# A change to a kernel

A Trainium2 kernel in Tile. Each change is traced through the code before it is run; then its result is given, and at the end why.

## The inputs

From the reference program:

~~~python
D_MODEL = 1024
BATCH = 1
SEQ = 1024
DEPTH = 1
GRID_W = 64
CTX_LEN = 256
N_DIR = 2
N_BRANCH = 2
EPS = 1e-6
LRU_WIDTH = 1024
LRU_HEADS = 16
LRU_HEAD_DIM = LRU_WIDTH // LRU_HEADS
LRU_CONV = 4
LRU_C = 8.0
SSD_INNER = 2 * D_MODEL
SSD_HEAD_DIM = 64
SSD_HEADS = SSD_INNER // SSD_HEAD_DIM
SSD_GROUPS = 4
SSD_STATE = 128
SSD_CONV = 4
SSD_CHUNK = 128
SSD_CONV_DIM = SSD_INNER + 2 * SSD_GROUPS * SSD_STATE
FFN_DIM = 2816
FFN_CONV = 3
IN_SIZES = (LRU_WIDTH, LRU_WIDTH, SSD_INNER, SSD_CONV_DIM, N_DIR * SSD_HEADS, N_BRANCH * D_MODEL)
IN_DIM = 2 * LRU_WIDTH + SSD_INNER + SSD_CONV_DIM + N_DIR * SSD_HEADS + N_BRANCH * D_MODEL
kernel_name = "hybrid_rglru_ssd_convffn_dit"
~~~

The reference program's inputs, by name, type and shape:

~~~text
x: float32 [1, 1024, 1024]
c: float32 [1, 1024]
ctx: float32 [1, 256, 1024]
c_ctx: float32 [1024]
ada_w: float32 [1, 1024, 6144]
ada_b: float32 [1, 6144]
norm_mix_w: float32 [1, 1024]
norm_ffn_w: float32 [1, 1024]
w_in: float32 [1, 1024, 9280]
lru_conv_w: float32 [1, 4, 1024]
lru_conv_b: float32 [1, 1024]
lru_wa: float32 [1, 2, 16, 64, 64]
lru_ba: float32 [1, 2, 1024]
lru_wx: float32 [1, 2, 16, 64, 64]
lru_bx: float32 [1, 2, 1024]
lru_lambda: float32 [1, 2, 1024]
lru_proj: float32 [1, 1024, 1024]
ssd_conv_w: float32 [1, 4, 3072]
ssd_conv_b: float32 [1, 3072]
ssd_dt_bias: float32 [1, 2, 32]
ssd_a_log: float32 [1, 2, 32]
ssd_d: float32 [1, 32]
ssd_norm_w: float32 [1, 2048]
ssd_proj: float32 [1, 2048, 1024]
w_out: float32 [1, 1024, 1024]
ffn_w_up: float32 [1, 1024, 5632]
ffn_conv_w: float32 [1, 3, 3, 2816]
ffn_conv_b: float32 [1, 2816]
ffn_w_down: float32 [1, 2816, 1024]
final_norm_w: float32 [1024]
~~~

## The kernel

This version passes the check below. Parts that the changes do not touch are left out, as marked.

~~~python
from contextlib import nullcontext
import numpy as np
import concourse.bass as bass
import concourse.tile as tile
from concourse import mybir
F32 = mybir.dt.float32
F32R = mybir.dt.float32r
AF = mybir.ActivationFunctionType
ALU = mybir.AluOpType
PSUM = bass.MemoryType.PSUM
DRAM = bass.MemoryType.DRAM
P = 128
D = 1024
T = 1024
TX = 256
KD = D // P
H = T // 2
NC = T // P
LRU_TILES = 8
XS_TILES = 16
GROUPS = 4
HEADS = 32
NF = 22
EPS = 1e-6
MIX_TILES = 72
M_LX, M_LG, M_Z, M_XS, M_B, M_C, M_GT = 0, 8, 16, 32, 48, 52, 56
VEC_LAYOUT = [
    ("norm_mix_w", 8), ("norm_ffn_w", 8), ("final_norm_w", 8), ("ada_b", 48),
    ("lru_conv_w", 32), ("lru_conv_b", 8), ("lru_ba", 16), ("lru_bx", 16), ("lru_lambda", 16),
    ("ssd_conv_w", 96), ("ssd_conv_b", 24), ("ssd_d", 16), ("ssd_norm_w", 16),
    ("ffn_conv_w", 198), ("ffn_conv_b", 22), ("cc", 16), ("dt_bias", 1), ("a_log", 1),
]
VOFF = {}
# ... lines 34 to 37 left out
NV = _n
class Builder:
    def __init__(self, nc, tc, A):
        self.nc, self.tc, self.A = nc, tc, A
        self.uid = 0
        self.wslot = 0
        self.groom = False
        self.turn = False
        self.wx = None
        self.pinned = False
        self.st = getattr(nc, self.STORE)
    STORE = "sync"
    def nm(self, s):
        self.uid += 1
        return f"{s}_{self.uid}"
    BUFS = {"L": 10, "adaw": 8, "raw": 2, "cacc": 4, "csg": 2, "row": 1, "xdg": 4}
    def t(self, pool, cols, tag, dt=F32, parts=P):
        shape = [parts] + (list(cols) if isinstance(cols, (list, tuple)) else [cols])
        kw = {"bufs": self.BUFS[tag]} if tag in self.BUFS else {}
        return pool.tile(shape, dt, tag=tag, name=self.nm(tag), **kw)
    def v(self, name, j=0, n=1, parts=P):
        o = VOFF[name] + j
        return self.vec[:parts, o : o + n]
    def dram(self, shape, tag):
        return self.dpool.tile(shape, F32, tag=tag, name=self.nm(tag))
    def wload(self, src, n=1024, kn=8):
        nc = self.nc
        with self.prio():
            raw = self.t(self.wp, n, "raw")
            nc.sync.dma_start(raw, src)
            self.wslot = (self.wslot + 1) % (3 if self.wx is not None else 2)
            pool = self.wx if self.wslot >= 2 else self.wp
            hi = self.t(pool, n, f"whi{self.wslot}", F32R)
            lo = self.t(pool, n, f"wlo{self.wslot}", F32R)
            self.split(raw, hi, lo)
        return hi.rearrange("p (k m) -> p k m", k=kn), lo.rearrange("p (k m) -> p k m", k=kn)
    HP = True
    def prio(self):
        return self.tc.high_priority() if self.HP else nullcontext()
    DRAIN = True
    LDRAIN = False
    def drain(self):
        return self.tc.high_priority() if self.DRAIN else nullcontext()
    def queue_weights(self, order, ahead):
        self.worder, self.wnext, self.wahead, self.wready = order, 0, ahead, {}
    def take(self, key):
        i = self.worder.index(key)
        while self.wnext < min(i + 1 + self.wahead, len(self.worder)):
            k = self.worder[self.wnext]
            self.wready[k] = self.wload(self.A["wdt"] if k[0] == "dt" else self.A["w1"][k[1]])
            self.wnext += 1
        return self.wready.pop(key)
    def dense(self, ps, w, xh, xl, spans, kn=8):
        for _ in self.gdense(ps, w, xh, xl, spans, kn):
            pass
    def gdense(self, ps, w, xh, xl, spans, kn=8, xo=0):
        nc = self.nc
        hi, lo = w
        for k in range(kn):
            for i, (a, b) in enumerate(((hi, xh), (hi, xl), (lo, xh))):
                for (s, e) in spans:
                    o = ps[s // H] if isinstance(ps, list) else ps[:, s:e]
                    nc.tensor.matmul(o, a[:, k, :], b[k][:, xo + s : xo + e],
                                     start=(k == 0 and i == 0), stop=(k == kn - 1 and i == 2))
            yield
    def halves(self):
        self.turn = not self.turn
        if self.turn:
            ps = self.t(self.psD, T, "d")
            return [ps[:, :H], ps[:, H:]]
        return [self.t(self.psS, H, "s") for _ in range(2)]
    @staticmethod
    def weave(main, side, ratio):
        acc = 0.0
        nm = ns = 0
        for _ in main:
            nm += 1
            acc += ratio
            while acc >= 1.0 and side is not None:
                acc -= 1.0
                if next(side, "end") == "end":
                    side = None
                else:
                    ns += 1
        if side is not None:
            for _ in side:
                ns += 1
        return nm, ns
    def stt(self, out, in0, s, in1, op0=ALU.mult, op1=ALU.add):
        self.pin(self.nc.vector.scalar_tensor_tensor(out, in0, s, in1, op0=op0, op1=op1))
    def tt(self, out, a, b, op=ALU.mult):
        return self.pin(self.nc.vector.tensor_tensor(out, a, b, op=op))
    def act(self, out, in_, f, **kw):
        return self.pin(self.nc.scalar.activation(out, in_, f, **kw))
    def split(self, x, hi, lo):
        self.act(hi, x, AF.Copy)
        self.tt(lo, x, hi.bitcast(F32), op=ALU.subtract)
    def conv1d(self, acc, ps, L, wname, bname, j, nt):
        w = [self.v(wname, tap * nt + j) for tap in range(4)]
        self.act(acc[:, :L], ps[:, :L], AF.Identity, bias=self.v(bname, j), scale=w[2])
        self.stt(acc[:, 1:L], ps[:, 0 : L - 1], w[1], acc[:, 1:L])
        self.stt(acc[:, 2:L], ps[:, 0 : L - 2], w[0], acc[:, 2:L])
        self.stt(acc[:, 0 : L - 1], ps[:, 1:L], w[3], acc[:, 0 : L - 1])
    def rsqrt(self, pool, ps, n, inv, tag):
        nc = self.nc
        v = self.t(pool, n, tag + "v")
        a = self.t(pool, n, tag + "a")
        r = self.t(pool, n, tag + "r")
        nc.vector.tensor_scalar(v, ps, inv, EPS, op0=ALU.mult, op1=ALU.add)
        self.act(a, v, AF.Sqrt)
        nc.vector.reciprocal(r, a)
        self.tt(a, r, r)
        self.tt(a, a, v)
        nc.vector.tensor_scalar(a, a, -0.5, 1.5, op0=ALU.mult, op1=ALU.add)
        self.tt(r, r, a)
        return r
    def token_rs(self, pool, parts, n, inv, tag, ps=None):
        nc = self.nc
        nch = n // P
        if ps is None:
            ps = self.t(self.psS, nch, "s")
        for c in range(nch):
            for i, q in enumerate(parts):
                nc.tensor.matmul(ps[:, c : c + 1], q[:, c * P : (c + 1) * P], self.ones[:, 0:1],
                                 start=(i == 0), stop=(i == len(parts) - 1))
        return self.rsqrt(pool, ps[:, :nch], nch, inv, tag)
    def spread(self, pool, r, out, tag):
        nc = self.nc
        for c in range(r.shape[1]):
            dg = self.t(pool, P, tag + "dg")
            nc.vector.tensor_scalar(dg, self.ident, r[:, c : c + 1], None, op0=ALU.mult)
            nc.tensor.matmul(out[:, c * P : (c + 1) * P], self.ones, dg, start=True, stop=True)
    def log1p01(self, e, d, s, q):
        nc = self.nc
        nc.vector.tensor_scalar_add(d, e, 2.0)
        nc.vector.reciprocal(s, d)
        self.tt(s, s, e)
        self.tt(d, s, s)
        nc.vector.tensor_scalar_mul(q, d, 2.0 / 15.0)
        for k in range(6, 0, -1):
            self.stt(q, q, 2.0 / (2 * k + 1), d, op0=ALU.add, op1=ALU.mult)
        self.stt(q, q, 2.0, s, op0=ALU.add, op1=ALU.mult)
        return q
    def dt_chain(self, get, x, L, chunk):
        nc = self.nc
        nch = L // chunk
        e = get("e")
        self.stt(e, x, -1.0, x, op0=ALU.mult, op1=ALU.min)
        self.act(e, e, AF.Exp)
        q = self.log1p01(e, get("d"), get("s"), get("q"))
        yield
        self.stt(x, x, 0.0, q, op0=ALU.max, op1=ALU.add)
        nc.vector.tensor_scalar(e, x, self.a_neg, None, op0=ALU.mult)
        yield
        cs = get("d")
# ... lines 193 to 196 left out
        nc.gpsimd.memset(rmv[64:128, :, chunk - 1 : chunk], 0.0)
        nc.vector.tensor_tensor_scan(cs[0:64, :], rm[0:64, :], e[0:64, :], 0.0, op0=ALU.mult, op1=ALU.add)
        nc.vector.tensor_tensor_scan(cs[64:128, ::-1], rm[64:128, ::-1], e[64:128, ::-1], 0.0,
                                     op0=ALU.mult, op1=ALU.add)
        yield
        end = self.t(self.cpool, nch, "dtend")
        csv = cs.rearrange("p (c q) -> p c q", q=chunk)
        nc.vector.tensor_copy(end[0:64, :], csv[0:64, :, chunk - 1])
# ... lines 205 to 207 left out
        for (p0, ev) in ((0, end[0:64, :]), (64, end[64:128, ::-1])):
            self.tt(wv[p0 : p0 + 64], ev.unsqueeze(2).to_broadcast([64, nch, chunk]), csv[p0 : p0 + 64], op=ALU.subtract)
        self.act(w, w, AF.Exp)
        self.tt(w, w, x)
        self.dt_out = (cs, w, end)
    def to_tokens(self, src, nch, dst, halves, scale=1.0):
        nc = self.nc
        ps = self.t(self.psS, [nch, P], "s")
        for c in range(nch):
            nc.tensor.transpose(ps[:, c, :], src[:, c * P : (c + 1) * P], self.ident)
        for d in range(2):
            for hf in range(halves):
                o = d * 64 + hf * 32
                self.act(dst[:, hf * nch : (hf + 1) * nch, :, 2 * d : 2 * d + 2],
                         ps[:, :, o : o + 32].rearrange("p c (j h) -> p c j h", h=2), AF.Copy, scale=scale)
    def setup(self, cpool):
        nc, A = self.nc, self.A
        self.cpool = cpool
        self.vec = self.t(cpool, NV, "vec")
        nc.sync.dma_start(self.vec, A["vec"])
        self.ident = self.t(cpool, P, "ident")
        self.ones = self.t(cpool, P, "ones")
        nc.gpsimd.memset(self.ones, 1.0)
        nc.gpsimd.affine_select(out=self.ident, in_=self.ones, pattern=[[1, P]], compare_op=ALU.is_equal,
                                fill=0.0, base=0, channel_multiplier=-1)
        self.mods = self.t(cpool, [48], "mods")
        self.sv = self.t(cpool, [16, 2], "sv")
        self.sc = self.t(cpool, [8, 2], "sc")
        self.sc2 = self.t(cpool, [8], "sc2")
        self.a_neg = self.t(cpool, 1, "aneg")
        self.act(self.a_neg, self.v("a_log"), AF.Exp)
        nc.vector.tensor_scalar_mul(self.a_neg, self.a_neg, -1.0)
    def lam_chain(self, cpool, pool):
        nc = self.nc
        lam = self.v("lru_lambda", n=16)
        e = self.t(pool, 16, "lame")
        m = self.t(pool, 16, "lamm")
        self.nls = self.t(cpool, 16, "nls")
        self.pls = self.t(cpool, 16, "pls")
        self.stt(e, lam, -1.0, lam, op0=ALU.mult, op1=ALU.min)
        self.act(e, e, AF.Exp)
        q = self.log1p01(e, *[self.t(pool, 16, "lam" + c) for c in "dsq"])
        nc.vector.tensor_scalar(m, lam, 0.0, -1.0, op0=ALU.min, op1=ALU.mult)
        self.tt(m, m, q, op=ALU.add)
        nc.vector.tensor_scalar_mul(self.nls, m, 4.0)
        nc.vector.tensor_scalar_mul(self.pls, m, -8.0)
    def ada_group(self, pool, q, w, scc):
        nc = self.nc
        ps = self.t(self.psS, 256, "s")
        for k in range(8):
            for g in range(4):
                nc.tensor.matmul(ps[32 * g : 32 * g + 32, :], scc[:, k, :], w[k][:, g * 256 : g * 256 + 256],
                                 start=(k == 0), stop=(k == 7))
        yield
        row = self.t(pool, 256, "row")
        self.act(row, ps, AF.Copy)
        pt = self.t(self.psS, [2, 4, 2], "s")
        pick = self.ident.rearrange("p (g c) -> p g c", c=32)[:, :, 0:2]
        for i in range(2):
            nc.tensor.matmul(pt[:, i], row[:, i * P : (i + 1) * P], pick, start=True, stop=True)
        o = VOFF["ada_b"]
        bias = self.vec[:, o : o + 16].rearrange("p (s b) -> p s b", s=2)[:, :, 4 * q : 4 * q + 4]
        sv = self.sv.rearrange("p (s b) x -> p s b x", s=2)[:, :, 4 * q : 4 * q + 4, :]
        for i in range(2):
            self.tt(sv[:, i], pt[:, i], bias[:, i].unsqueeze(2).to_broadcast([P, 4, 2]), op=ALU.add)
        self.stt(self.sc[:, 4 * q : 4 * q + 4, :], sv[:, 1], 1.0,
                 self.v("norm_mix_w", 4 * q, 4).unsqueeze(2).to_broadcast([P, 4, 2]), op0=ALU.add, op1=ALU.mult)
        yield
    def ada_rest(self, p1):
        nc, A = self.nc, self.A
        crow = self.t(p1, 1024, "crow")
        nc.sync.dma_start(crow, A["crows"][0].partition_broadcast(P))
        self.act(crow, crow, AF.Silu)
        for i in range(32):
            w = self.t(p1, 1024, "adar")
            nc.sync.dma_start(w, A["ada2"][i])
            nc.vector.tensor_tensor_reduce(w, w, crow, 1.0, 0.0, op0=ALU.mult, op1=ALU.add,
                                           accum_out=self.mods[:, 16 + i : 17 + i])
            yield
    def ada_rest_end(self):
        self.tt(self.mods[:, 16:48], self.mods[:, 16:48], self.v("ada_b", 16, 32), op=ALU.add)
        self.stt(self.sc2, self.mods[:, 32:40], 1.0, self.v("norm_ffn_w", n=8), op0=ALU.add, op1=ALU.mult)
    def modulate(self, t, src, rs, xh, xl, scale, shift):
        self.stt(t, src, scale, rs, op0=ALU.mult, op1=ALU.mult)
        self.act(xh, t, AF.Identity, bias=shift)
        self.stt(xl, t, shift, xh.bitcast(F32), op0=ALU.add, op1=ALU.subtract)
    def start(self, cpool, ch, cl):
        nc, tc, A = self.nc, self.tc, self.A
        with tc.tile_pool(name="st1", bufs=1) as p1, tc.tile_pool(name="st2", bufs=2) as p2:
            cx = self.t(p1, [8, TX], "cx")
            xk = [self.t(p1, T, f"xk{k}") for k in range(KD)]
            for k in range(KD):
                nc.sync.dma_start(xk[k], A["xT"][k])
            nc.sync.dma_start(cx, A["ctxT"])
            aw = [[self.t(self.pH, T, f"H{8 + k}") for k in range(8)], [self.t(p2, T, "adaw") for k in range(8)]]
            for k in range(8):
                nc.sync.dma_start(aw[0][k], A["ada1"][0, k])
            scc = self.t(p1, [8, 32], "scc")
            nc.gpsimd.memset(scc, 0.0)
            self.lam_chain(cpool, p1)
            self.act(scc[:, :, 0:2], self.v("cc", n=16).rearrange("p (k i) -> p k i", i=2), AF.Silu)
            self.warm = self.t(cpool, 1, "warm")
            self.act(self.warm, self.ones[:, 0:1], AF.Sqrt)
            def norm_context():
                sq = [self.t(self.pH, [4, TX], f"H{h}") for h in range(2)]
                for h in range(2):
                    self.act(sq[h], cx[:, 4 * h : 4 * h + 4, :], AF.Square)
                self.tt(sq[0], sq[0], sq[1], op=ALU.add)
                self.tt(sq[0][:, 0:2], sq[0][:, 0:2], sq[0][:, 2:4], op=ALU.add)
                cr = self.token_rs(p1, [sq[0][:, 0], sq[0][:, 1]], TX, 1.0 / D, "cr")
                pcr = self.t(self.psS, TX, "s")
                self.spread(p2, cr, pcr, "x")
                crs = self.t(p1, TX, "ssc")
                self.act(crs, pcr, AF.Copy)
                return crs
            def norm_latent():
                ssx = self.t(p1, T, "ssx")
                for k in range(KD):
                    s2 = ssx if k == 0 else self.t(p2, T, "modt")
                    self.act(s2, xk[k], AF.Square)
                    if k:
                        self.tt(ssx, ssx, s2, op=ALU.add)
                xr = self.token_rs(p1, [ssx], T, 1.0 / D, "xr")
                pxr = [self.t(self.psS, H, "s") for _ in range(2)]
                xrs = self.t(p1, T, "ssx")
                for i in range(2):
                    self.spread(p2, xr[:, 4 * i : 4 * i + 4], pxr[i], "x")
                    self.act(xrs[:, i * H : i * H + H], pxr[i], AF.Copy)
                return xrs
            xrs = norm_latent()
            crs = norm_context()
            self.xh, self.xl = [], []
            def mod(k):
                self.modulate(cx[:, k, :], cx[:, k, :], crs, ch[k], cl[k], self.sc[:, k, 1:2], self.sv[:, k, 1:2])
                self.xh.append(self.t(self.pH, T, f"H{2 * k}", F32R))
                self.xl.append(self.t(self.pH, T, f"H{2 * k + 1}", F32R))
                self.modulate(xk[k], xk[k], xrs, self.xh[k], self.xl[k], self.sc[:, k, 0:1], self.sv[:, k, 0:1])
            order = [("dt", -1), ("lx", M_LX), ("lg", M_LG)]
            self.wahead = 0
            ws = [self.take(key) for key in order[:2]]
            for k in range(8):
                nc.sync.dma_start(aw[1][k], A["ada1"][1, k])
            ws.append(self.take(order[2]))
            groups = [self.ada_group(p2, q, aw[q], scc) for q in range(2)]
            for _ in groups[0]:
                pass
            self.wahead = self.AHEAD[0]
            self.pre = [self.t(self.psS, TX, "s"), self.t(self.psS, TX, "s"),
                        self.t(self.psD, T, "d"), self.t(self.psD, T, "d")]
            X = [(0, TX)]
            gens = [self.gdense(self.pre[0], ws[0], ch, cl, X), self.gdense(self.pre[1], ws[1], ch, cl, X),
                    self.gdense(self.pre[2], ws[1], self.xh, self.xl, self.FULL),
                    self.gdense(self.pre[3], ws[2], self.xh, self.xl, self.FULL)]
            for k in range(KD):
                mod(k)
                if k in (1, 2):
                    next(groups[1])
                for g in gens:
                    next(g)
    def first(self, cpool):
        nc, tc, A = self.nc, self.tc, self.A
        self.s0_d = self.dram([XS_TILES, P, 2 * P], "s0d")
        self.a_d = self.dram([LRU_TILES, P, T], "ad")
        self.gate_d = self.dram([16, P, T], "gated")
        order = [("dt", -1)]
        cts = [M_B + i for i in range(4)] + [M_XS + i for i in range(16)]
        b = self.SHARE
        share = [cts[b[j] : b[j + 1]] for j in range(LRU_TILES)]
        for j in range(LRU_TILES):
            n = self.FIRST_CTX if j else 0
            cx = [("cx", m) for m in share[j]]
            order += [("lx", M_LX + j)] + cx[:n] + [("lg", M_LG + j)] + cx[n:]
        order += [("g", M_GT + i) for i in range(self.EARLY)]
        with tc.tile_pool(name="cx1", bufs=1) as p1:
            self.ch = [self.t(p1, TX, f"ch{k}", F32R) for k in range(KD)]
            self.cl = [self.t(p1, TX, f"cl{k}", F32R) for k in range(KD)]
            hp, self.HP = self.HP, False
            self.queue_weights(order, self.AHEAD[0])
            self.start(cpool, self.ch, self.cl)
            with tc.tile_pool(name="lr1", bufs=1) as q1, tc.tile_pool(name="lr2", bufs=2) as q2:
                self.q1, self.q2 = q1, q2
                self.wtok = self.t(q1, [2, 16, 4], "cwtok")
                self.bt = {}
                self.HP = hp
                tails = []
                back = None
                for j in range(LRU_TILES):
                    self.weave(self.lru_main(j, share[j], tails), back, self.RATIO[0])
                    back = self.chain(*([self.dt_context(q1)] if j == 0 else []), self.lru_back(j))
                self.weave(self.chain(*tails, *[self.gate(i) for i in range(self.EARLY)]), back, self.RATIO[6])
    AHEAD = (2, 1)
    SHARE = (0, 2, 5, 8, 11, 14, 17, 20, 20)
    EARLY = 1
    RATIO = (0.85, 2.5, 0.5, 3, 1, 1, 3)
    @staticmethod
    def chain(*gens):
        for g in gens:
            yield from g
    def dt_context(self, q1):
        x = self.t(q1, TX, "L")
        self.act(x, self.pre[0], AF.Identity, bias=self.v("dt_bias"))
        yield from self.dt_chain(lambda c: self.t(q1, TX, "L"), x, TX, TX)
        yield
        self.to_tokens(self.dt_out[1], 2, self.wtok, 1)
        yield
    def lru_main(self, j, share, tails):
        steps = self.lru_steps(j, share, tails)
        for i, _ in enumerate(steps):
            yield
            if i % self.EVERY == 0 and len(tails) > self.KEEP and next(tails[0], "end") == "end":
                tails.pop(0)
    FIRST_CTX = 1
    LAG = 3
    EVERY = 2
    KEEP = 2
    def lru_steps(self, j, share, tails):
        n = self.FIRST_CTX if j else 0
        for key in self.lru_front(j):
            yield
            if key == "lx":
                for m in share[:n]:
                    yield from self.context(m, tails)
        for m in share[n:]:
            yield from self.context(m, tails)
    def context(self, m, tails):
        while len(tails) > self.LAG:
            yield from tails.pop(0)
        yield from self.context_front(m, tails)
    def context_front(self, m, tails):
        w = self.take(("cx", m))
        ps = self.t(self.psS, TX, "s")
# ... lines 439 to 477 left out
    def lru_front(self, j):
        nc, A, p1, p2 = self.nc, self.A, self.q1, self.q2
        L = TX + T
# ... lines 481 to 503 left out
        self.tt(ul, u, uh.bitcast(F32), op=ALU.subtract)
# ... lines 505 to 513 left out
    def lru_back(self, j):
        nc, A, p1 = self.nc, self.A, self.q1
        u, uh, ul, gh, gl, ge = self.lru_state
        L = TX + T
        parts = [(0, TX), (TX, TX + H), (TX + H, L)]
# ... lines 519 to 559 left out
    FULL = [(0, H), (H, T)]
    def ssd(self):
        nc, tc, A = self.nc, self.tc, self.A
        F = self.FULL
# ... lines 564 to 567 left out
        with tc.tile_pool(name="sc1", bufs=1) as q1, tc.tile_pool(name="sg1", bufs=1) as g1, \
                tc.tile_pool(name="sp1", bufs=1) as p1, tc.tile_pool(name="sp2", bufs=2) as p2:
# ... lines 570 to 615 left out
        self.to_tokens(cs, 4, cst, 2, scale=-1.0)
# ... lines 617 to 622 left out
    def load_E(self, j, hf):
        E = self.t(self.p2, [2, 2, 4, P], "E")
        self.nc.sync.dma_start(E.rearrange("p h d c l -> p (h d c l)"),
                               self.tok[3][j, hf].rearrange("h d t -> (h d t)").partition_broadcast(P))
        self.E[j, hf] = E
    def load_R(self, j, hf):
        self.R = self.t(self.p1, [2, H], "R")
        for h in range(2):
            self.nc.sync.dma_start(self.R[h * 64 : h * 64 + 64].rearrange("p d t -> p (d t)"),
                                   self.tok[3][j, hf, h].rearrange("d t -> (d t)").partition_broadcast(64))
    LATE = 4
    LEAD = 2
    def gates_of(self, j):
        mid = 16 - self.EARLY - self.LATE
        if j == XS_TILES:
            return range(16 - self.LATE, 16)
        i = self.EARLY + j - (XS_TILES - mid)
        return range(i, i + 1) if i >= self.EARLY else range(0)
    def ssd_order(self):
        order = []
        for j in range(XS_TILES):
            if j % 4 == 0:
                order += [("B", M_B + j // 4), ("C", M_C + j // 4)]
            order += [("x", M_XS + j), ("z", M_Z + j)] + [("g", M_GT + i) for i in self.gates_of(j)]
        return order + [("g", M_GT + i) for i in self.gates_of(XS_TILES)]
    def ssd_front(self, j):
        g1, p1, p2, F = self.g1, self.p1, self.p2, self.FULL
# ... lines 650 to 668 left out
        ps = self.t(self.psD, T, "d")
# ... lines 670 to 684 left out
    def gate(self, i):
        w = self.take(("g", M_GT + i))
        ps = self.t(self.psD, T, "d")
        yield from self.gdense(ps, w, self.xh, self.xl, self.FULL)
        for hf in range(2):
            sg = self.t(self.gp, H, "sg")
            with self.drain():
                self.act(sg, ps[:, hf * H : hf * H + H], AF.Copy)
            self.st.dma_start(self.gate_d[i, :, hf * H : hf * H + H], sg)
        yield
    def group_prep(self, g):
        nc, g1 = self.nc, self.g1
        BT, CT = self.bc[g]
        btok = self.t(g1, [NC, P], "btok")
        GU = self.t(g1, [NC, P], "GU")
        GL = self.t(g1, [NC, P], "GL")
# ... lines 701 to 718 left out
    def group_end(self, g):
        nc, p1 = self.nc, self.p1
        ssq = self.grp[g][4]
        rs = self.token_rs(p1, [ssq], T, 1.0 / 512, "grs")
        yield
        pst = self.t(self.psS, P, "s")
        nc.tensor.transpose(pst[:NC, :], rs, self.ident)
        rst = self.t(p1, P, "rst", parts=NC)
        self.act(rst, pst[:NC, :], AF.Copy)
        self.st.dma_start(self.rs_d[g], rst)
        yield
# ... lines 730 to 742 left out
        for _ in range(self.LEAD):
# ... lines 744 to 747 left out
    def ssd_end(self):
        j = XS_TILES - 1
        yield from self.ssd_back(j)
        yield from self.ssd_y(j, 1)
        yield from self.group_end(GROUPS - 1)
    def ssd_tokens(self, j):
        nc, p1 = self.nc, self.p1
# ... lines 755 to 757 left out
        S = self.t(p1, [NC, 2, P], "S")
# ... lines 759 to 778 left out
        for s2 in range(0, 7, 2):
# ... lines 780 to 791 left out
    def ssd_decay(self, j, hf):
        dtt, cst = self.tok[:2]
        _, _, GU, GL, _ = self.grp[j // 4]
        c0 = hf * 4
        E = self.E.pop((j, hf))
        m = self.t(self.p2, [2, 4, P], "m0")
        self.yst[j]["m"][hf] = m
        parts = [(h, c) for h in range(2) for c in range(4)]
# ... lines 800 to 817 left out
    def ssd_y(self, j, hf):
        nc, p1, p2 = self.nc, self.p1, self.p2
        CT, _, _, _, ssq = self.grp[j // 4]
# ... lines 821 to 824 left out
        R = self.R
# ... lines 826 to 858 left out
    def both(a, b):
        live = [a, b]
        while live:
            for x in list(live):
                if next(x, "end") == "end":
                    live.remove(x)
                else:
                    yield
    def merge(self, pA, pM):
        nc, tc, A = self.nc, self.tc, self.A
        F = self.FULL
        with tc.tile_pool(name="mg1", bufs=1) as p1, tc.tile_pool(name="mg2", bufs=2) as p2:
# ... lines 871 to 922 left out
        return mh, ml
    def gate_room(self, pool):
        self.groom = not self.groom
        return self.t(self.gp, H, "sg") if self.groom else self.t(pool, H, "ga")
    def sumsq(self, pool, ssq, x, m):
        n = x.shape[-1]
        if m == 0:
            self.act(ssq, x, AF.Square)
        elif m < 7:
            sq = self.t(self.gp, H, "sg")[:, :n]
            self.act(sq, x, AF.Square)
            self.tt(ssq, ssq, sq, op=ALU.add)
        else:
            sq = self.t(pool, H, "sql")[:, :n]
            self.tt(sq, x, x)
            return sq
    def norm(self, parts, n, apply, wait):
        p1, p2 = self.p1, self.p2
        for _ in range(wait[0]):
            yield
        r = self.token_rs(p1, parts, n, 1.0 / D, "fr", self.t(self.psD, T, "d"))
        for _ in range(wait[1]):
            yield
        ps = self.t(self.psD, T, "d")[:, :n]
# ... lines 947 to 951 left out
    def wout(self, mh, ml, x1, hf, sums):
        s, e = hf * H, hf * H + H
        ssq = self.t(self.p2, H, "ssq")
        self.act(self.warm, self.ones[:, 0:1], AF.Sqrt)
        for m in range(8):
            w = self.wload(self.A["wout"][m])
            ps = self.t(self.psS, H, "s")
            yield from self.gdense(ps, w, mh, ml, [(0, H)], xo=s)
            o = x1[m][:, s:e]
            self.stt(o, ps, self.mods[:, 16 + m : 17 + m], o)
            last = self.sumsq(self.p1, ssq, o, m)
        sums[hf] = [ssq, last]
    ROUNDS = [(0, 7), (7, 14), (14, 22)]
    PRODUCTS = ("11", "12", "s2", "s1", "s3", "s4", "22")
    CLASSIC = 2
    AHEAD_SPLIT = 3
    def pin(self, ins):
        return self.tc.keep_in_program_order(ins) if self.pinned else ins
    def ptt(self, out, a, b, op):
        self.pin(self.nc.gpsimd.tensor_tensor(out, a, b, op=op))
# ... lines 972 to 993 left out
    def conv2d(self, f, ps, ready=None):
# ... lines 995 to 1009 left out
    def up_load(self, f, i, x):
        r = self.t(x["pA"], T, f"A{12 + 2 * (f % 2) + i}")
        self.pin(self.nc.sync.dma_start(r, self.A["wup"][f + NF * i]))
        x["raw"].setdefault(f, []).append(r)
    def up_sum(self, f, i, x):
        u, v = x["raw"][f]
        if i == 0:
            q = self.t(self.wp, T, "raw")
            a, b = x["sums"][f] = (q[:, :H], q[:, H:])
            self.ptt(a, v[:, :H], v[:, H:], ALU.add)
        else:
            a, b = x["sums"][f]
            self.ptt(b, a, u[:, :H], ALU.subtract)
# ... lines 1023 to 1025 left out
        src = {"11": u[:, :H], "12": u[:, H:], "22": v[:, H:], "s1": a, "s2": b, "s3": a, "s4": b}[p]
# ... lines 1027 to 1042 left out
        ps = st["z"] if p in ("s3", "22") else st["u"][:, :H] if p == "12" else st["u"][:, H:]
# ... lines 1044 to 1071 left out
    def apart(self, q, st, p):
        other = st.get("copy") if p == "12" else st.get("sum") if p in ("s2", "s1", "s4") else None
        if other is not None:
            self.tc.declare_no_dep(q.ins, other.ins, reason="bank")
    def after(self, q, other):
        self.tc.add_manual_dep(q.ins, other.ins.name, mybir.DependencyInfo(
            mybir.DependencyClass.Sync, mybir.DependencyReason.DATA), reason="bank")
    def up_post(self, f, x):
        st = x["st"][f]
        yield from self.conv2d(f, st["u"], st["sum"])
        acc = self.convacc
        self.act(acc, acc, AF.Gelu_apprx_tanh)
        yield
        for i, v in ((1, st["s4"]), (0, st["s2"])):
            self.tt(acc[:, i * H : i * H + H], acc[:, i * H : i * H + H], v)
        yield
        self.pin(self.st.dma_start(self.h_d[f], acc))
        del x["st"][f]
        yield
# ... lines 1091 to 1104 left out
        self.pinned = True
# ... lines 1106 to 1128 left out
        self.pinned = False
        x["side"] = side
    H_ROOM = (("A0", "A1"), ("A2", "A3"), ("H4", "H5"), ("H6", "H7"), ("A4", "A5"), ("A6", "A7"), ("A8", "A9"),
# ... lines 1132 to 1134 left out
    WD_ROOM = (("A10", "A11"), ("H12", "H13"), ("H14", "H15"), ("H0", "H1"), ("H2", "H3"), ("H8", "H9"),
               ("H10", "H11"), ("A12", "A13"))
    def room(self, x, tag, dt=F32R):
        return self.t(x["pA"] if tag[0] == "A" else self.pH, T, tag, dt)
    def hload(self, f, x, raw=None, pool=False):
        raw = self.t(self.p2, T, "facc") if raw is None else raw
        self.pin(self.nc.sync.dma_start(raw, self.h_d[f]))
        h, l = [self.room(x, q) for q in self.H_ROOM[f]]
        self.act(h, raw, AF.Copy)
        (self.ptt if pool else self.tt)(l, raw, h.bitcast(F32), ALU.subtract)
        x["h"][f] = (h, l)
    def down(self, r, x):
        a, b = self.ROUNDS[r]
        kn = b - a
        xh, xl = [x["h"][f][0] for f in range(a, b)], [x["h"][f][1] for f in range(a, b)]
# ... lines 1150 to 1163 left out
    PIECES = [(0, 512), (512, 768), (768, 1024)]
# ... lines 1165 to 1168 left out
        xh, xl = [x["h"][f][0] for f in range(a, b)], [x["h"][f][1] for f in range(a, b)]
# ... lines 1170 to 1188 left out
    WAIT = (5, 3)
    def tail(self, mh, ml, pA, pM, out):
        nc, tc = self.nc, self.tc
        with tc.tile_pool(name="t1", bufs=1) as self.p1, tc.tile_pool(name="t2", bufs=2) as self.p2:
# ... lines 1193 to 1204 left out
            def apply0(k, rs):
                t = self.t(self.p2, T, "facc")[:, :H]
                self.stt(t, x1[k][:, :H], self.sc2[:, k : k + 1], rs, op0=ALU.mult, op1=ALU.mult)
                shift = self.mods[:, 24 + k : 25 + k]
                xh, xl = first[k]
                self.act(xh, t, AF.Identity, bias=shift)
                if k < 4:
                    self.act(b11[k], t, AF.Identity, bias=shift)
                self.stt(xl, t, shift, xh.bitcast(F32), op0=ALU.add, op1=ALU.subtract)
            def apply1(k, rs):
                i = k % 4
                if k < 4:
                    both[i] = halves(self.t(self.pH, T, f"H{12 + i}"))
                q = both[i][k // 4]
                self.stt(q, x1[k][:, H:], self.sc2[:, k : k + 1], rs, op0=ALU.mult, op1=ALU.mult)
                shift = self.mods[:, 24 + k : 25 + k]
                h, l = room(f"H{i}" if k < 4 else f"H{8 + i}")
                self.act(h, q, AF.Identity, bias=shift)
                self.act(q, q, AF.Identity, bias=shift)
                self.tt(l, q, h.bitcast(F32), op=ALU.subtract)
                x["b"]["t12" if k < 4 else "s4"][i] = (h, l)
            def part(p, k, src, tag, tt=self.tt):
                q = room(tag)
                self.act(q[0], src, AF.Copy)
                tt(q[1], src, q[0].bitcast(F32), ALU.subtract)
                x["b"][p][k] = q
# ... lines 1231 to 1245 left out
            def blocks_late():
                for _ in range(2):
                    yield
                for k in range(4):
                    a = self.t(self.p1, H, "s4")
                    (bh, bl), (th, tl) = [[q.bitcast(F32) for q in x["b"][p][k]] for p in ("12", "s2")]
                    self.tt(a, bh, th, op=ALU.subtract)
                    self.tt(a, a, bl, op=ALU.add)
                    self.tt(a, a, tl, op=ALU.subtract)
                    yield
                    part("22", k, a, f"H{k}")
                    yield
            def final(i):
                s, e = self.PIECES[i]
                def apply(k, rs):
                    o = x1[k][:, s:e]
                    self.stt(o, o, self.v("final_norm_w", k), rs, op0=ALU.mult, op1=ALU.mult)
                    nc.sync.dma_start(out[k, :, s:e], o)
                return self.norm(sums[i], e - s, apply, self.WAIT if i < len(self.PIECES) - 1 else (0, 0))
            for m in range(8):
                nc.sync.dma_start(x1[m], self.A["xT"][m])
            C = self.CLASSIC
# ... lines 1268 to 1283 left out
    def build(self, out):
        nc, tc = self.nc, self.tc
        with tc.tile_pool(name="consts", bufs=1) as cpool, \
                tc.tile_pool(name="dr", bufs=1, space=DRAM) as dpool, \
                tc.tile_pool(name="pH", bufs=1) as pH, \
                tc.tile_pool(name="psD", bufs=2, space=PSUM) as self.psD, \
                tc.tile_pool(name="psS", bufs=4, space=PSUM) as self.psS, \
                tc.tile_pool(name="wp", bufs=1) as self.wp:
            self.dpool, self.pH = dpool, pH
            self.setup(cpool)
            with tc.tile_pool(name="gp", bufs=1) as self.gp:
                with tc.tile_pool(name="wx1", bufs=1) as self.wx:
# ... lines 1296 to 1298 left out
                with tc.tile_pool(name="pA", bufs=1) as pA, tc.tile_pool(name="pM", bufs=1) as pM:
                    mh, ml = self.merge(pA, pM)
                    self.tail(mh, ml, pA, pM, out)
def host_layout(i):
    f = lambda a: np.ascontiguousarray(a)
    cols = lambda a: np.asarray(a).reshape(-1, P).T
    def tiles(w, kn):
        k, n = w.shape
        return f(w.reshape(kn, P, n // P, P).transpose(2, 1, 0, 3).reshape(n // P, P, kn * P))
# ... lines 1308 to 1312 left out
    out["w1"] = tiles(np.concatenate([w_in[:, :7168], w_in[:, 7232:]], axis=1), 8)
    wd = w_in[:, 7168:7232]
    wd = np.concatenate([wd[:, :32], wd[:, :32], wd[:, 32:], wd[:, 32:]], axis=1)
    out["wdt"] = tiles(wd, 8)[0]
# ... lines 1317 to 1324 left out
    ada1 = ada[:, :2048].reshape(8, P, 2, 8, 128)
# ... lines 1326 to 1349 left out
def kernel(**inputs):
# ... lines 1351 to 1354 left out
    arrays, A = {}, {}
    for n, a in lay.items():
        arrays[f"in_{n}"] = a
        A[n] = nc.dram_tensor(f"in_{n}", a.shape, F32, kind="ExternalInput").ap()
    out = nc.dram_tensor("out_t", (KD, P, T), F32, kind="ExternalOutput").ap()
# ... lines 1360 to 1365 left out
~~~

## The check

Each version is built for the chip and then run in the instruction-level simulator with its race detector on. The run must end, and the outputs must be finite and agree with the reference within bounds. A version can fail by a data race, a semaphore race, a deadlock, NaN or inf, wrong values, a read of memory that it has not written, or a refusal by the build. The simulator fills memory that was never written with NaN and refuses most reads of bytes that still belong to an earlier tile. Tile gives a tile its slot at its first write; tiles of one tag take their slots in the order in which the code first writes them, while other ready work may be reordered; a deadlock over slots is found when the kernel is built.

## Change 1, to the kernel above

~~~diff
--- before.py
+++ after.py
@@ -60,11 +60,12 @@
         return self.vec[:parts, o : o + n]
     def dram(self, shape, tag):
         return self.dpool.tile(shape, F32, tag=tag, name=self.nm(tag))
-    def wload(self, src, n=1024, kn=8):
+    def wload(self, src, n=1024, kn=8, raw=None):
         nc = self.nc
         with self.prio():
-            raw = self.t(self.wp, n, "raw")
-            nc.sync.dma_start(raw, src)
+            if raw is None:
+                raw = self.t(self.wp, n, "raw")
+                nc.sync.dma_start(raw, src)
             self.wslot = (self.wslot + 1) % (3 if self.wx is not None else 2)
             pool = self.wx if self.wslot >= 2 else self.wp
             hi = self.t(pool, n, f"whi{self.wslot}", F32R)
@@ -97,8 +98,8 @@
             for i, (a, b) in enumerate(((hi, xh), (hi, xl), (lo, xh))):
                 for (s, e) in spans:
                     o = ps[s // H] if isinstance(ps, list) else ps[:, s:e]
-                    nc.tensor.matmul(o, a[:, k, :], b[k][:, xo + s : xo + e],
-                                     start=(k == 0 and i == 0), stop=(k == kn - 1 and i == 2))
+                    self.pin(nc.tensor.matmul(o, a[:, k, :], b[k][:, xo + s : xo + e],
+                                              start=(k == 0 and i == 0), stop=(k == kn - 1 and i == 2)))
             yield
     def halves(self):
         self.turn = not self.turn
@@ -143,30 +144,32 @@
         v = self.t(pool, n, tag + "v")
         a = self.t(pool, n, tag + "a")
         r = self.t(pool, n, tag + "r")
-        nc.vector.tensor_scalar(v, ps, inv, EPS, op0=ALU.mult, op1=ALU.add)
+        self.pin(nc.vector.tensor_scalar(v, ps, inv, EPS, op0=ALU.mult, op1=ALU.add))
         self.act(a, v, AF.Sqrt)
-        nc.vector.reciprocal(r, a)
+        self.pin(nc.vector.reciprocal(r, a))
         self.tt(a, r, r)
         self.tt(a, a, v)
-        nc.vector.tensor_scalar(a, a, -0.5, 1.5, op0=ALU.mult, op1=ALU.add)
+        self.pin(nc.vector.tensor_scalar(a, a, -0.5, 1.5, op0=ALU.mult, op1=ALU.add))
         self.tt(r, r, a)
         return r
     def token_rs(self, pool, parts, n, inv, tag, ps=None):
-        nc = self.nc
         nch = n // P
         if ps is None:
             ps = self.t(self.psS, nch, "s")
+        self.token_sums(ps, parts, nch)
+        return self.rsqrt(pool, ps[:, :nch], nch, inv, tag)
+    def token_sums(self, ps, parts, nch):
+        nc = self.nc
         for c in range(nch):
             for i, q in enumerate(parts):
-                nc.tensor.matmul(ps[:, c : c + 1], q[:, c * P : (c + 1) * P], self.ones[:, 0:1],
-                                 start=(i == 0), stop=(i == len(parts) - 1))
-        return self.rsqrt(pool, ps[:, :nch], nch, inv, tag)
+                self.pin(nc.tensor.matmul(ps[:, c : c + 1], q[:, c * P : (c + 1) * P], self.ones[:, 0:1],
+                                          start=(i == 0), stop=(i == len(parts) - 1)))
     def spread(self, pool, r, out, tag):
         nc = self.nc
         for c in range(r.shape[1]):
             dg = self.t(pool, P, tag + "dg")
-            nc.vector.tensor_scalar(dg, self.ident, r[:, c : c + 1], None, op0=ALU.mult)
-            nc.tensor.matmul(out[:, c * P : (c + 1) * P], self.ones, dg, start=True, stop=True)
+            self.pin(nc.vector.tensor_scalar(dg, self.ident, r[:, c : c + 1], None, op0=ALU.mult))
+            self.pin(nc.tensor.matmul(out[:, c * P : (c + 1) * P], self.ones, dg, start=True, stop=True))
     def log1p01(self, e, d, s, q):
         nc = self.nc
         nc.vector.tensor_scalar_add(d, e, 2.0)
@@ -235,8 +238,6 @@
         self.sc = self.t(cpool, [8, 2], "sc")
         self.sc2 = self.t(cpool, [8], "sc2")
         self.a_neg = self.t(cpool, 1, "aneg")
-        self.act(self.a_neg, self.v("a_log"), AF.Exp)
-        nc.vector.tensor_scalar_mul(self.a_neg, self.a_neg, -1.0)
     def lam_chain(self, cpool, pool):
         nc = self.nc
         lam = self.v("lru_lambda", n=16)
@@ -256,15 +257,15 @@
         ps = self.t(self.psS, 256, "s")
         for k in range(8):
             for g in range(4):
-                nc.tensor.matmul(ps[32 * g : 32 * g + 32, :], scc[:, k, :], w[k][:, g * 256 : g * 256 + 256],
-                                 start=(k == 0), stop=(k == 7))
+                self.pin(nc.tensor.matmul(ps[32 * g : 32 * g + 32, :], scc[:, k, :], w[k][:, g * 256 : g * 256 + 256],
+                                          start=(k == 0), stop=(k == 7)))
         yield
         row = self.t(pool, 256, "row")
         self.act(row, ps, AF.Copy)
         pt = self.t(self.psS, [2, 4, 2], "s")
         pick = self.ident.rearrange("p (g c) -> p g c", c=32)[:, :, 0:2]
         for i in range(2):
-            nc.tensor.matmul(pt[:, i], row[:, i * P : (i + 1) * P], pick, start=True, stop=True)
+            self.pin(nc.tensor.matmul(pt[:, i], row[:, i * P : (i + 1) * P], pick, start=True, stop=True))
         o = VOFF["ada_b"]
         bias = self.vec[:, o : o + 16].rearrange("p (s b) -> p s b", s=2)[:, :, 4 * q : 4 * q + 4]
         sv = self.sv.rearrange("p (s b) x -> p s b x", s=2)[:, :, 4 * q : 4 * q + 4, :]
@@ -302,68 +303,96 @@
             aw = [[self.t(self.pH, T, f"H{8 + k}") for k in range(8)], [self.t(p2, T, "adaw") for k in range(8)]]
             for k in range(8):
                 nc.sync.dma_start(aw[0][k], A["ada1"][0, k])
+            order = [("dt", -1), ("lx", M_LX), ("lg", M_LG)]
+            raws = []
+            for i, (key, m) in enumerate(order):
+                raws.append(self.t(self.wp, T, "raw") if i < 2 else self.t(self.pH, T, "H7"))
+                nc.sync.dma_start(raws[i], A["wdt"] if key == "dt" else A["w1"][m])
+            for k in range(8):
+                nc.sync.dma_start(aw[1][k], A["ada1"][1, k])
             scc = self.t(p1, [8, 32], "scc")
             nc.gpsimd.memset(scc, 0.0)
+            self.pinned = True
+            self.act(self.a_neg, self.v("a_log"), AF.Exp)
             self.lam_chain(cpool, p1)
+            self.pin(nc.vector.tensor_scalar_mul(self.a_neg, self.a_neg, -1.0))
             self.act(scc[:, :, 0:2], self.v("cc", n=16).rearrange("p (k i) -> p k i", i=2), AF.Silu)
             self.warm = self.t(cpool, 1, "warm")
+            px = self.t(self.psS, 8, "s")
+            pairs = []
+            for k in range(KD):
+                sq = self.t(self.pH, T, f"H{k}" if k < 6 else "H6") if k != 7 else self.t(p1, T, "sq7")
+                self.act(sq, xk[k], AF.Square)
+                pairs.append(sq)
+                if k % 2:
+                    self.tt(pairs[k - 1], pairs[k - 1], sq, op=ALU.add)
+            sq = [self.t(self.pH, [4, TX], f"H{1 + 2 * h}") for h in range(2)]
+            for h in range(2):
+                self.act(sq[h], cx[:, 4 * h : 4 * h + 4, :], AF.Square)
             self.act(self.warm, self.ones[:, 0:1], AF.Sqrt)
-            def norm_context():
-                sq = [self.t(self.pH, [4, TX], f"H{h}") for h in range(2)]
-                for h in range(2):
-                    self.act(sq[h], cx[:, 4 * h : 4 * h + 4, :], AF.Square)
-                self.tt(sq[0], sq[0], sq[1], op=ALU.add)
-                self.tt(sq[0][:, 0:2], sq[0][:, 0:2], sq[0][:, 2:4], op=ALU.add)
-                cr = self.token_rs(p1, [sq[0][:, 0], sq[0][:, 1]], TX, 1.0 / D, "cr")
-                pcr = self.t(self.psS, TX, "s")
-                self.spread(p2, cr, pcr, "x")
-                crs = self.t(p1, TX, "ssc")
-                self.act(crs, pcr, AF.Copy)
-                return crs
-            def norm_latent():
-                ssx = self.t(p1, T, "ssx")
-                for k in range(KD):
-                    s2 = ssx if k == 0 else self.t(p2, T, "modt")
-                    self.act(s2, xk[k], AF.Square)
-                    if k:
-                        self.tt(ssx, ssx, s2, op=ALU.add)
-                xr = self.token_rs(p1, [ssx], T, 1.0 / D, "xr")
-                pxr = [self.t(self.psS, H, "s") for _ in range(2)]
-                xrs = self.t(p1, T, "ssx")
-                for i in range(2):
-                    self.spread(p2, xr[:, 4 * i : 4 * i + 4], pxr[i], "x")
-                    self.act(xrs[:, i * H : i * H + H], pxr[i], AF.Copy)
-                return xrs
-            xrs = norm_latent()
-            crs = norm_context()
+            self.token_sums(px, pairs[::2], 8)
+            xr = self.rsqrt(p1, px, 8, 1.0 / D, "xr")
+            self.tt(sq[0], sq[0], sq[1], op=ALU.add)
+            pxr = self.t(self.psD, T, "d")
+            self.spread(p2, xr, pxr, "x")
+            self.tt(sq[0][:, 0:2], sq[0][:, 0:2], sq[0][:, 2:4], op=ALU.add)
+            pc = self.t(self.psS, 2, "s")
+            self.token_sums(pc, [sq[0][:, 0], sq[0][:, 1]], 2)
+            def scaled(k):
+                for (s, e) in self.FULL:
+                    self.tt(xk[k][:, s:e], xk[k][:, s:e], pxr[:, s:e])
+            scaled(0)
+            cr = self.rsqrt(p1, pc, 2, 1.0 / D, "cr")
+            pcr = self.t(self.psS, TX, "s")
+            self.spread(p2, cr, pcr, "x")
+            scaled(1)
+            for h in range(2):
+                c = cx[:, 4 * h : 4 * h + 4, :]
+                self.tt(c, c, pcr.unsqueeze(1).to_broadcast([P, 4, TX]))
+            groups = [self.ada_group(p2, q, aw[q], scc) for q in range(2)]
+            next(groups[0])
+            next(groups[0])
             self.xh, self.xl = [], []
-            def mod(k):
-                self.modulate(cx[:, k, :], cx[:, k, :], crs, ch[k], cl[k], self.sc[:, k, 1:2], self.sv[:, k, 1:2])
+            ws = [self.wload(None, raw=raws[0])]
+            def ctx(k):
+                self.pin(nc.vector.tensor_scalar(cx[:, k, :], cx[:, k, :], self.sc[:, k, 1:2], self.sv[:, k, 1:2],
+                                                 op0=ALU.mult, op1=ALU.add))
+                self.act(ch[k], cx[:, k, :], AF.Copy)
+            def latent(k):
                 self.xh.append(self.t(self.pH, T, f"H{2 * k}", F32R))
                 self.xl.append(self.t(self.pH, T, f"H{2 * k + 1}", F32R))
-                self.modulate(xk[k], xk[k], xrs, self.xh[k], self.xl[k], self.sc[:, k, 0:1], self.sv[:, k, 0:1])
-            order = [("dt", -1), ("lx", M_LX), ("lg", M_LG)]
-            self.wahead = 0
-            ws = [self.take(key) for key in order[:2]]
-            for k in range(8):
-                nc.sync.dma_start(aw[1][k], A["ada1"][1, k])
-            ws.append(self.take(order[2]))
-            groups = [self.ada_group(p2, q, aw[q], scc) for q in range(2)]
-            for _ in groups[0]:
-                pass
-            self.wahead = self.AHEAD[0]
-            self.pre = [self.t(self.psS, TX, "s"), self.t(self.psS, TX, "s"),
-                        self.t(self.psD, T, "d"), self.t(self.psD, T, "d")]
+                self.act(xk[k], xk[k], AF.Identity, bias=self.sv[:, k, 0:1], scale=self.sc[:, k, 0:1])
+                self.act(self.xh[k], xk[k], AF.Copy)
+            def low(k):
+                self.tt(cl[k], cx[:, k, :], ch[k].bitcast(F32), op=ALU.subtract)
+                self.tt(self.xl[k], xk[k], self.xh[k].bitcast(F32), op=ALU.subtract)
+            self.pre = [self.t(self.psS, TX, "s"), self.t(self.psS, TX, "s"), self.t(self.psD, T, "d"), None]
             X = [(0, TX)]
+            ctx(0)
+            latent(0)
+            ws.append(self.wload(None, raw=raws[1]))
             gens = [self.gdense(self.pre[0], ws[0], ch, cl, X), self.gdense(self.pre[1], ws[1], ch, cl, X),
-                    self.gdense(self.pre[2], ws[1], self.xh, self.xl, self.FULL),
-                    self.gdense(self.pre[3], ws[2], self.xh, self.xl, self.FULL)]
+                    self.gdense(self.pre[2], ws[1], self.xh, self.xl, self.FULL)]
             for k in range(KD):
-                mod(k)
-                if k in (1, 2):
+                if k + 2 < KD:
+                    scaled(k + 2)
+                if k == 3:
                     next(groups[1])
+                if k + 1 < KD:
+                    ctx(k + 1)
+                    latent(k + 1)
+                low(k)
+                if k == 0:
+                    ws.append(self.wload(None, raw=raws[2]))
                 for g in gens:
                     next(g)
+                if k == 5:
+                    self.pre[3] = self.t(self.psD, T, "d")
+                    gens.append(self.gdense(self.pre[3], ws[2], self.xh, self.xl, self.FULL))
+                    for _ in range(6):
+                        next(gens[3])
+            self.pinned = False
+            self.wnext = 3
     def first(self, cpool):
         nc, tc, A = self.nc, self.tc, self.A
         self.s0_d = self.dram([XS_TILES, P, 2 * P], "s0d")
~~~

### Trace

1. Hunks in diff order.
 - `wload`: optional `raw`; if given, no `raw` tile and no DMA are made.
 - `gdense`, `rsqrt`, `token_rs`, `spread`, `ada_group`: instructions pass through `pin`; `token_sums` is split out.
 - `setup`: the two `a_neg` instructions move into `start`.
 - `start`: raw loads go early (two `raw` slots, one `H7`); squares go to H0..H6 and `sq7`, with pairs added; context squares go to H1 and H3; `px`, `pc`, `pcr` are in psS and `pxr` in psD; `scaled` multiplies xk in place; `ctx`, `latent` and `low` replace `modulate`.
 - Group 0 is advanced twice before the loop and group 1 inside it; `pre[3]` is made at k=5; `wnext = 3` is set at the end.

2. Weights. `raws` takes both buffers of tag `raw` (bufs 2) for dt and lx, and H7 for lg. The three `wload` calls still advance `wslot` through 1, 2, 0. H7's next tile is `xl[3]`, made by `latent(3)` in trip k=2. `wload(None, raw=raws[2])` runs in trip k=0, so its reads precede that reuse in code order. The order list in `first` starts dt, lx0, then lg0 (j=0 has n=0), so index 3 is the first context weight and `wnext = 3` points at it. The three keys were popped from `wready` before, and now they never enter it. `wahead` is set to AHEAD[0] by `queue_weights`. How `lru_front` takes its weights for j=0 is left out. Nothing wrong shows.

3. `a_neg`. Exp writes it, `lam_chain` comes between, then the -1.0 multiply. Its reader is `dt_chain`, reached through `dt_context` after `start`. Ordered by data.

4. H tags in the norm. Squares k=0..5 are in H0..H5, k=6 in H6, k=7 in `sq7`. Pairs kept are H0, H2, H4, H6. Is H1 free for the context square? Its old tile was read by the add at k=1, issued earlier; H3 likewise at k=3. `latent(0)` takes H0 and H1 after `token_sums(px, ...)` and the pc sums. `latent(1)` takes H2 and H3, and `latent(2)` takes H4 and H5. `latent(4)` takes H8 and H9, whose `aw[0]` tiles were read by group 0's first step before the loop. All reuse follows the last readers.

5. PSUM sums. `px` has 8 columns of 4 parts each. Each column's group closes before the next column's start clears the bits; the Trainium skill says starting clears bits and not data, so finished columns stay. `pc` has 2 columns of 2 parts. Both are right.

6. psS slots (4). First writes go px, pc, pcr, group 0 `ps`, `pt`, `pre[0]`, `pre[1]`, then group 1 `ps`. px and pc are read by rsqrt, pcr by the two context multiplies, and group 0 `ps` by the row copy, all earlier in code order than the later claims. During the loop two are held by `pre` and one goes to group 1. No wait on a later instruction arises.

7. psD slots (2). `pxr` takes one and `pre[2]` the other. `pre[3]` needs `pxr` released. `scaled(k + 2)` last runs with 7 in trip k=5, before `pre[3]` is created in that same trip. The six catch-up steps need xh and xl for k=0..5, and `low(5)` has run. Two more steps at k=6 and 7 make eight. The slot order does not close a cycle.

8. Operands. `self.tt(xk, xk, pxr)` has one SBUF and one PSUM input, and so does the broadcast of `pcr` over cx. The Trainium skill allows a VectorE instruction at most one PSUM tensor input, so these are legal. The [P,1] scalars of `ctx` are fp32 in SBUF.

9. Space. `sq7` adds 4096 bytes per partition; `ssx` (4096), `ssc` (1024) and two `modt` (8192) go. The pool shrinks.

10. Arithmetic. `scaled` gives x times rs; `latent` then gives sc·x·rs + sv, as `modulate` did. `low` subtracts the rounded high part. `ctx` does the same with column 1. Values agree provided sc and sv hold the modulation for every k.

11. Who writes sc and sv? In `ada_group`, the first `next` runs the 32 matmuls up to the first `yield`. The second runs `row`, `pt`, `self.tt(sv[:, i], ...)` and `self.stt(self.sc[:, 4 * q : 4 * q + 4, :], ...)`, up to the second `yield`. Group 0 gets `next(groups[0])` twice, so blocks 0..3 are written.

12. Does group 1 get two steps? The old loop had `if k in (1, 2): next(groups[1])`, two trips. The new loop has `if k == 3:` with a single `next(groups[1])`. Trips 0, 1, 2 do not advance it; trip 3 runs the matmuls only and stops at the first `yield`; trips 4..7 do not advance it. No `for _ in groups[1]` or other advance is printed in `start`, and `groups` is a local name, so no left-out line elsewhere can advance it. The sv and sc writes for blocks 4..7 are therefore never emitted.

13. First reads of them. In the same trip k=3, after that `next`, `ctx(k + 1)` is `ctx(4)`: it reads `self.sc[:, 4, 1:2]` and `self.sv[:, 4, 1:2]`. `latent(4)` reads `self.sv[:, 4, 0:1]` and `self.sc[:, 4, 0:1]`. Could other code fill them? `setup` only creates `sv` and `sc`, with no memset; `ada_rest` writes `mods` columns 16..47, another tile. sv block b lies at rows b and 8+b. Group 0 with q=0 writes rows 0..3 and 8..11, while `self.sv[:, 4]` is row 4, not written. Row 4 is shift block 4, group 1's. Both operands are unwritten bytes.

14. Group 1's `ps` is written and never read. Its slot is released after its own accessors, so no slot deadlock comes from it.

15. Weighing. Slots, banks, operand rules and H reuse close on the printed lines. The missing second advance of group 1 is certain on every schedule: `ctx(4)` and `latent(4)` read sc and sv entries that no instruction writes. The unwritten read comes before any NaN in xh, ch or the outputs, so the forecast is a read of never-written memory, with NaN as the next likely report.

Verdict before the run: it reads memory that it has not written, or goes out of bounds (chance of passing: 2 in 100).

### Result

The version read memory that it had not written, or went out of bounds.

~~~text
RuntimeError: Attempt to read data for sbuf tensor sc_6_80 (id: 11) accessed memory that's uninitialized
~~~

## Trying a fix

Steps 12 and 13 found this fault. `sc_6_80` is the tile `sc`, the sixth name that `nm` hands out. Its group 1 blocks lack their writes when `ctx(4)` reads them. The second step of `groups[1]` must run in trip 3, before `ctx(k + 1)`.

~~~diff
--- before.py
+++ after.py
@@ -378,4 +378,5 @@
                     scaled(k + 2)
                 if k == 3:
+                    next(groups[1])
                     next(groups[1])
                 if k + 1 < KD:
~~~

The second step emits `row`, `pt` and the writes of `sv` and `sc` blocks 4 to 7 before `ctx(4)` and `latent(4)` read them. New is one psS tile: `pre[0]`, `pre[1]`, group 1 `ps` and `pt` make four, which the pool holds, and `row` reuses a slot whose readers came earlier. The left-out lines of `lru_front` and a numeric or ordering fault hidden behind the stop remain as smaller risks. Chance of passing: 87 in 100.

The patched version passed the check.

The run confirms that the second `next(groups[1])`, placed before `ctx(k + 1)`, closes the fault, and that the four psS tiles find slots. It does not test the patched version on a chip. The patch cures the fault: it restores the missing writes, adds no needless wait and keeps the whole change. Nothing is given up except that group 1's two steps now share trip 3. The second step need not run in trip 3 itself: by the code the writes must only be emitted before `ctx(4)`, so both steps could also stand in earlier trips, as they did before the change (not run). No second place needs mending; group 0 already gets two steps.

## Why change 1 failed

The deciding rule is the check's: memory never written is filled with NaN, and most reads of it are refused, here the read of `sc`. The kernel before the change was protected by `if k in (1, 2):`, which advanced group 1 twice before index 4 was used. A chip would be harmed too: by the code, blocks 4..7 of both latent and context would be scaled and shifted by whatever bytes lay in SBUF (not run).

The trace in hindsight. The forecast was right, by the real cause; steps 11 to 13 decided it. Recounted: 32 matmuls, weight slots 1, 2, 0, six catch-up steps plus two making eight, and `scaled(7)` in trip 5 before `pre[3]`, all agree with the code. Step 2 left one point open, how `lru_front` takes its j=0 weights, since those lines are left out. The pass of the patched version, which adds only one line, settles that point and the slot, bank and H-tag questions of steps 2 to 7 for the simulator.

To carry over. When a change moves the `next` calls that drive a generator, count its yields against the advances left, and check that the step holding the writes runs before the first index that reads them.
